# A change to a kernel

A Trainium2 kernel in raw Bass. Each change is traced through the code before it is run; then its result is given, and at the end why.

## The inputs

From the reference program:

~~~python
D_MODEL = 1024
BATCH = 1
SEQ = 512
DEPTH = 1
DEC_BATCH = 8
DEC_SEQ = 4
PAST_LEN = 4096
PAGE_SIZE = 128
C_CONV = D_MODEL
CONF_KERNEL = 31
EXPAND = 2
D_INNER = EXPAND * D_MODEL
HEADDIM = 64
N_HEADS_SSM = D_INNER // HEADDIM
N_GROUPS = 8
HEADS_PER_GROUP = N_HEADS_SSM // N_GROUPS
D_STATE = 128
SSM_CONV = 4
CONV_DIM = D_INNER + 2 * N_GROUPS * D_STATE
CHUNK = 128
D_FF = 4 * D_MODEL
EPS = 1e-6
OFF_CONF = 0
OFF_GATE = OFF_CONF + 2 * C_CONV
OFF_Z = OFF_GATE + 2 * D_MODEL
OFF_XBC = OFF_Z + D_INNER
OFF_DT = OFF_XBC + CONV_DIM
IN_COLS = OFF_DT + N_HEADS_SSM
kernel_name = "hybrid_conformer_ssd_decoder_step"
_drawn_inputs = setup_inputs
def setup_inputs(seed: int = 0) -> dict:
    key = jax.random.key(seed)
    ks = jax.random.split(key, 32)
    f32 = jnp.float32
    def nrm(k, shape, scale):
        return jax.random.normal(k, shape, f32) * scale
    def gain(k, shape):
        return 1.0 + 0.05 * jax.random.normal(k, shape, f32)
    dt0 = jnp.exp(jax.random.uniform(ks[15], (DEPTH, N_HEADS_SSM), f32, np.log(1e-3), np.log(1e-1)))
    dt_bias = dt0 + jnp.log(-jnp.expm1(-dt0))
    return {
        "x_prompt": nrm(ks[0], (BATCH, SEQ, D_MODEL), 1.0),
        "x_sample": nrm(ks[1], (DEC_BATCH, DEC_SEQ, D_MODEL), 1.0),
        "state_conf_conv": nrm(ks[2], (DEPTH, DEC_BATCH, CONF_KERNEL - 1, C_CONV), 1.0),
        "state_ssm_conv": nrm(ks[3], (DEPTH, DEC_BATCH, SSM_CONV - 1, CONV_DIM), 1.0),
        "state_ssm": nrm(ks[4], (DEPTH, DEC_BATCH, N_HEADS_SSM, HEADDIM, D_STATE), 0.5),
        "g_mix": gain(ks[5], (DEPTH, D_MODEL)),
        "w_in": nrm(ks[6], (DEPTH, D_MODEL, IN_COLS), D_MODEL ** -0.5),
        "conf_dw_w": nrm(ks[7], (DEPTH, CONF_KERNEL, C_CONV), CONF_KERNEL ** -0.5),
        "conf_dw_b": nrm(ks[8], (DEPTH, C_CONV), 0.02),
        "conf_ln_g": gain(ks[9], (DEPTH, C_CONV)),
        "conf_ln_b": nrm(ks[10], (DEPTH, C_CONV), 0.02),
        "conf_w_pw": nrm(ks[11], (DEPTH, C_CONV, D_MODEL), C_CONV ** -0.5),
        "conf_b_pw": nrm(ks[12], (DEPTH, D_MODEL), 0.02),
        "ssm_conv_w": nrm(ks[13], (DEPTH, SSM_CONV, CONV_DIM), SSM_CONV ** -0.5),
        "ssm_conv_b": nrm(ks[14], (DEPTH, CONV_DIM), 0.02),
        "ssm_dt_bias": dt_bias,
        "ssm_a_log": jnp.log(jax.random.uniform(ks[16], (DEPTH, N_HEADS_SSM), f32, 1.0, 16.0)),
        "ssm_d": gain(ks[17], (DEPTH, N_HEADS_SSM)),
        "ssm_norm_g": gain(ks[18], (DEPTH, D_INNER)),
        "ssm_w_out": nrm(ks[19], (DEPTH, D_INNER, D_MODEL), D_INNER ** -0.5),
        "w_out": nrm(ks[20], (DEPTH, D_MODEL, D_MODEL), D_MODEL ** -0.5),
        "g_ffn": gain(ks[21], (DEPTH, D_MODEL)),
        "w_up": nrm(ks[22], (DEPTH, D_MODEL, D_FF), D_MODEL ** -0.5),
        "w_down": nrm(ks[23], (DEPTH, D_FF, D_MODEL), D_FF ** -0.5),
        "g_final": gain(ks[24], (D_MODEL,)),
    }
def setup_inputs(seed=0):
    import zlib
    import numpy as np
    out = dict(_drawn_inputs(seed))
    spreads = {}
    factors = {'conf_dw_b': 4.934,
     'conf_ln_g': 3.182,
     'conf_ln_b': 8.0,
     'conf_b_pw': 5.777,
     'ssm_d': 26.115,
     'ssm_norm_g': 3.207}
    for name, (base, spread) in spreads.items():
        noise = np.random.default_rng([zlib.crc32(name.encode()), seed]).standard_normal(out[name].shape)
        drawn = base * np.exp(spread * noise) if base else spread * noise
        out[name] = __import__('jax').numpy.asarray(drawn.astype(out[name].dtype))
    for name, factor in factors.items():
        out[name] = (out[name] * factor).astype(out[name].dtype)
    return out
~~~

## The kernel

This version passes the check below. Parts that the changes do not touch are left out, as marked.

~~~python
from contextlib import ExitStack
import numpy as np
import concourse.bass as bass
from concourse import mybir
F32 = mybir.dt.float32
F32R = mybir.dt.float32r
BF16 = mybir.dt.bfloat16
ALU = mybir.AluOpType
ACT = mybir.ActivationFunctionType
AX = mybir.AxisListType
P = 128
D_MODEL = 1024
KT = D_MODEL // P
SEQ, NSEQ, TDEC = 512, 8, 4
NDEC = NSEQ * TDEC
T = SEQ + NDEC
H2 = T // 2
GROUPS, HPG, HD, NST = 8, 4, 64, 128
HEADS = GROUPS * HPG
CK, SK = 31, 4
CPRE, SPRE = CK - 1, SK - 1
CHUNK = 128
NCH = SEQ // CHUNK
# ... lines 24 to 29 stand in the diff
_at = 0
for _name, _n in [("g_mix", 8), ("conf_w", 8 * CK), ("conf_b", 8), ("ln_g", 8), ("ln_b", 8), ("b_pw", 8),
                  ("ssm_w", 32 * SK), ("ssm_b", 32), ("d_skip", 16), ("norm_g", 16), ("g_ffn", 8),
                  ("g_final", 8)]:
    PARAMS[_name] = (_at, _n)
    _at += _n
NPAR = _at
class Steps:
    def __init__(self, eng, sem):
        self.eng, self.sem, self.base, self.n = eng, sem, 0, 0
    def did(self, ins):
        ins.then_inc(self.sem, 1)
        self.n += 1
        return self.n
    def need(self, step):
        self.eng.wait_ge(self.sem, self.base + step)
# ... lines 46 to 51 left out
def hybrid_layer(nc, x_all, w_all, w_dt, par, dt_par, conf_state, conv_state, ssm_state,
                 y_out, conf_out, conv_out, hp_out, hs_out):
    ctx = ExitStack()
    with ctx:
        def sb(name, shape, dt=F32):
            return ctx.enter_context(nc.sbuf_tensor(name, shape, dt))
        def sem(name):
            return ctx.enter_context(nc.semaphore(name))
        y_dram = nc.dram_tensor("y_scratch", (GROUPS, P, 2, T), F32, kind="Internal").ap()
        cc_dram = nc.dram_tensor("cc_scratch", (GROUPS, P, T), F32, kind="Internal").ap()
        gate_dram = nc.dram_tensor("gate_scratch", (GROUPS, P, 2, T), F32, kind="Internal").ap()
        w_raw = sb("w_raw", [P, 2, KT * BW])
        w_hi = sb("w_hi", [P, 2, KT * BW], F32R)
# ... lines 65 to 73 stand in the diff
        ident_bf = sb("ident_bf", [P, P], BF16)
        mask_bf = sb("mask_bf", [P, P], BF16)
        mask_dec = sb("mask_dec", [NDEC, NDEC], BF16)
        seq_mask = sb("seq_mask", [NDEC, NSEQ])
# ... lines 78 to 85 left out
        exp_last = sb("exp_last", [P, NCH + NSEQ, HEADS])
        pars = sb("pars", [P, NPAR])
# ... lines 88 to 91 left out
        d_cur = sb("d_cur", [P, 4, NDEC])[:, :, :]
        d_z = sb("d_z", [P, 2, NDEC])[:, :, :]
        ARENA = 17920
        arena = sb("arena", [P, ARENA])
        def views(*fields, at=0, space=arena, size=ARENA):
            out = []
            for shape in fields:
                n = int(np.prod(shape))
                v = space[:, at:at + n]
                if len(shape) == 2:
                    v = v.rearrange("p (a b) -> p a b", b=shape[1])
                elif len(shape) == 3:
                    v = v.rearrange("p (a b c) -> p a b c", b=shape[1], c=shape[2])
                out.append(v)
# ... lines 106 to 131 stand in the diff
        (h_sb, x_in, o_sq, o_ssum, o_rstd, f_r, f_v, f_s, o_y), _ = views(
            (KT, T), (2, T), (2, T), (T,), (T,), (2, T), (2, T), (2, T), (2, T))
        psum = [ctx.enter_context(nc.psum_tensor(f"main{s}", [P, 2, 512], F32)) for s in range(2)]
        pt = ctx.enter_context(nc.psum_tensor("pt", [P, 512], F32))
        ps = ctx.enter_context(nc.psum_tensor("ps", [P, 512], F32))
        py = ctx.enter_context(nc.psum_tensor("py", [P, 512], F32))
        ph = ctx.enter_context(nc.psum_tensor("ph", [P, 512], F32))
        def main(t):
            return psum[t % 2][:, :, 0:H2]
        def halves(ap):
            return ap.rearrange("p (a b) -> p a b", a=2)
        def par1(name, i, n=1):
            at, _ = PARAMS[name]
            return pars[:, bass.ds(at + i, n)]
# ... lines 146 to 149 left out
        tile_done = sem("tile_done")
        tile_free = [sem(f"tile_free{s}") for s in range(2)]
# ... lines 152 to 160 left out
        raw_ready, conv4_s, sil_th, sil_ready, dec_saved = (sem(n) for n in (
            "raw_ready", "conv4_s", "sil_th", "sil_ready", "dec_saved"))
        z_act, z_ready, glu_act, glu_ready, cc_ready = (sem(n) for n in (
            "z_act", "z_ready", "glu_act", "glu_ready", "cc_ready"))
        e_psum, e_ready, pt_done, ps_done, decay_ready, m_ready, ys_done, h_ready, y_done = (sem(n) for n in (
# ... lines 166 to 176 left out
        d_off, d_pt, d_ps, d_bn_s, d_dec_s, d_m_s, d_y, d_add, d_r3, d_ycur, d_sq_s, d_ssum_s, d_stat, \
            d_rstd_s, d_yn_s, yn_st, ys_hi, ys_ready, st_in, st_ready, st_st = (sem(n) for n in (
# ... lines 179 to 181 left out
        cc_in, l_stat, l_mean_s, l_xc, l_sq_s, l_ssum_s, l_stat2, l_rstd_s, l_t, l_th_s, l_sil, cc_hi_s, cc_ready2 = (
# ... lines 183 to 194 left out
        def _(sp):
            half = KT // 2
            for i in range(2):
# ... lines 198 to 200 left out
                if i == 0:
                    sp.dma_start(pars[:, :], par).then_inc(par_s, 16)
# ... lines 203 to 212 left out
        def _(pool):
# ... lines 214 to 223 left out
            pool.memset(scan_keep[:, SEQ:T:TDEC], 0.0).then_inc(const_s, 1)
# ... lines 225 to 255 left out
            pool.memset(raw[:, :, 0:SPRE], 0.0).then_inc(const_s, 1)
            pool.memset(gx[:, 0:CPRE], 0.0).then_inc(const_s, 1)
# ... lines 258 to 268 left out
            def conf_prefix(g):
                held(cstate_in, 16 * g + 16)
                pool.tensor_copy(gd[:, :, 0:CPRE], cstate).then_inc(cpre_ready, 1)
                held(cpre_ready, g + 1)
            def save_conv_state(g):
                held(raw_ready, 4 * g + 4)
                pool.tensor_copy(sout[:, :, 0:SPRE], raw[:, :, SEQ:SEQ + SPRE])
                pool.tensor_copy(sout[:, :, SPRE:].rearrange("p a (b c) -> p a b c", c=SPRE),
                                 raw_d[:, :, :, TDEC:TDEC + SPRE]).then_inc(sout_copied, 1)
                pool.wait_ge(sout_copied, g + 1)
                pool.dma_start(conv_out[bass.ds(g, 1), :, :].rearrange("a p n -> p (a n)"),
                               sout.rearrange("p a b -> p (a b)")).then_inc(sout_st, 16)
            def save_conf_state(g):
                held(glu_ready, g + 1)
                pool.tensor_copy(cout[:, 0:CPRE], gx[:, SEQ:SEQ + CPRE])
                pool.tensor_copy(cout[:, CPRE:].rearrange("p (b c) -> p b c", c=CPRE),
                                 gd[:, :, TDEC:TDEC + CPRE]).then_inc(cout_copied, 1)
# ... lines 286 to 288 left out
            def add_cc(p):
                pool.wait_ge(cc_ready, p + 1)
                pool.dma_start(cc_dram[bass.ds(p, 1), :, :].rearrange("a p n -> p (a n)"), ccs).then_inc(cc_st, 16)
                pool.tensor_tensor(cc_sum[:, :], cc_sum[:, :], ccs, ALU.add).then_inc(cc_added, 1)
# ... lines 293 to 298 left out
            def store_hp(p):
                pool.wait_ge(y_done, p + 1)
                pool.dma_start(hp_out[bass.ds(p, 1), :, :].rearrange("a p n -> p (a n)"), h_t).then_inc(ssd_st, 16)
# ... lines 302 to 305 left out
            def store_yn(p):
                pool.wait_ge(d_yn_s, p + 1)
# ... lines 308 to 347 left out
            def store_gates(i):
                for m in range(2):
                    pool.wait_ge(tile_free[m], B_GATES + i + 1)
                    pool.dma_start(gate_dram[i][:, m, :], gates_sb[:, m, :]).then_inc(gates_st[m], 16)
            def load_yn(i):
                pool.dma_start(y_ld[:, i % 2, :, :], y_dram[i]).then_inc(y_in[i % 2], 16)
# ... lines 354 to 358 left out
            pool.wait_ge(sil_ready, 4 * GROUPS)
# ... lines 360 to 383 left out
            for m in range(KT):
                if m >= 2:
                    pool.wait_ge(tile_free[m % 2], B_WOUT + (m - 2) // 2 + 1)
# ... lines 387 to 393 left out
        def _(pe):
            def fill(b, rhs_hi, rhs_lo, t0, m0=0, m1=2):
                bs, be, count = b
                for m in range(m0, m1):
# ... lines 398 to 400 left out
                    if count(t) is not None:
                        pe.wait_ge(tile_free[t % 2], count(t))
                    for hf in range(2):
                        for k in range(KT):
                            at = k * BW + m * P
# ... lines 406 to 409 left out
                    last.then_inc(tile_done, 1)
# ... lines 411 to 422 left out
            for k in range(KT):
                pe.wait_ge(u_ready, k + 1)
                for hf in range(2):
                    for j, (w, x) in enumerate(((wdt_hi, ra_hi), (wdt_hi, ra_lo), (wdt_lo, ra_hi))):
                        last = pe.matmul(psum[0][:, hf, 0:H2], w[:, k * P:(k + 1) * P],
                                         x[:, k, hf * H2:(hf + 1) * H2],
# ... lines 429 to 434 left out
            def ssd_e(p):
                pe.wait_ge(glu_ready, p + 1)
                for j, bank in enumerate((ph, py)):
                    pe.matmul(bank[:, :], pick_pair(p, j), acum_bf[:, 0:SEQ],
                              start=True, stop=True).then_inc(e_psum, 1)
            def ssd_1(c, p):
# ... lines 441 to 447 stand in the diff
                pe.matmul(pt[:, 3 * P:4 * P], sil[:, 2, cs], sil[:, 3, cs], start=True, stop=True)\
                    .then_inc(pt_done, 1)
                for h in range(HPG):
# ... lines 451 to 454 left out
            def ssd_2(c, p):
# ... lines 456 to 462 left out
                for h in range(HPG):
                    pe.matmul(py[(h % 2) * HD:(h % 2 + 1) * HD, (h // 2) * P:(h // 2 + 1) * P],
                              xdt[:, h * HD:(h + 1) * HD], m_t[:, h, :], start=True, stop=True,
                              skip_group_check=True)
                if c:
                    for j in range(2):
                        pe.matmul(py[:, 256 + j * P:256 + (j + 1) * P], h_t[:, j * P:(j + 1) * P], sil[:, 3, cs],
# ... lines 470 to 476 stand in the diff
                    for b in range(NSEQ):
                        tok = slice(TDEC * b, TDEC * (b + 1))
                        last = pe.matmul(py[:, 64 + j * NDEC + TDEC * b:64 + j * NDEC + TDEC * (b + 1)],
                                         st[:, b, j * P:(j + 1) * P], d_cur[:, 3, tok], start=True, stop=True,
                                         skip_group_check=True)
                last.then_inc(d_off, 1)
                for j in range(3):
                    pe.transpose(pt[0:NDEC, j * P:(j + 1) * P], d_cur[:, j, :], ident[:, :])
                pe.matmul(pt[0:NDEC, 384:384 + NDEC], d_cur[:, 2, :], d_cur[:, 3, :], start=True, stop=True)\
                    .then_inc(d_pt, 1)
                for h in range(HPG):
                    pe.matmul(ps[:, h * NDEC:(h + 1) * NDEC], pick_head(g, h),
                              acum_bf[:, SEQ:T], start=(h == 0), stop=False, skip_group_check=True)
                pe.matmul(ps[:, 0:HPG * NDEC], ident_bf[0:NDEC, :],
                          mask_dec[:, :].unsqueeze(1).broadcast_to([NDEC, HPG, NDEC]), start=False, stop=True,
                          skip_group_check=True)
                for j in range(2):
                    last = pe.matmul(ps[:, 128 + j * NDEC:128 + (j + 1) * NDEC],
                                     pick_pair(g, j), acum_bf[:, SEQ:T],
                                     start=True, stop=True, skip_group_check=True)
                last.then_inc(d_ps, 1)
# ... lines 498 to 512 left out
            def decode_end(g):
# ... lines 514 to 517 left out
                pe.matmul(pt[:, 0:NDEC], ones[:, :], d_ssum[:, SEQ:T], start=True, stop=True).then_inc(d_stat, 1)
# ... lines 519 to 611 left out
        def _(act):
            steps = Steps(act, act_c)
            def hi(b, s, turn):
                act.wait_ge(w_in[s], 16 * turn + 16)
                if not isinstance(b, int) or b >= 2:
                    act.wait_ge(tile_done, 2 * b - 2)
                act.activation(w_hi[:, s, :], w_raw[:, s, :], ACT.Copy).then_inc(w_hi_s, 1)
# ... lines 619 to 631 left out
            steps.need(n)
            act.activation(rstd0, rstd0, ACT.Exp, scale=-0.5).then_inc(n_rstd, 1)
            act.wait_ge(wdt_in, 16)
            act.activation(rb_hi[:, :, :].rearrange("p k t -> p (k t)")[:, 0:KT * P], wdt_raw, ACT.Copy)\
                .then_inc(wdt_hi_s, 1)
            for k in range(KT):
                act.wait_ge(n_xn, k + 1)
                act.activation(ra_hi[:, k, :], xn0[:, k % 2, :], ACT.Copy).then_inc(u_hi_s, 1)
# ... lines 640 to 642 left out
            act.activation(halves(dt_v), main(0), ACT.Identity, bias=dt_pars[:, 0:1]).then_inc(dt_act, 1)
# ... lines 644 to 647 left out
            def evac_raw(g, j, m, first):
                i = 2 * j + m
                if i == 0:
# ... lines 651 to 668 stand in the diff
                act.wait_ge(ps_done, NCH * p + c + 1)
                for h in range(HPG):
                    last = act.activation(decay[:, h, :], ps[:, h * P:(h + 1) * P], ACT.Exp,
                                          bias=nacum_nat[:, c, bass.ds(4 * p + h, 1)])
                last.then_inc(decay_ready, 1)
                act.activation(b_nat, pt[:, 2 * P:3 * P], ACT.Copy)
                for to, factor in ((xdt, dt_nat), (wxdt, dtw_nat)):
                    for h in range(HPG):
                        last = act.activation(to[:, h * HD:(h + 1) * HD], pt[:, h * HD:(h + 1) * HD], ACT.Copy,
                                              scale=factor[:, c, bass.ds(4 * p + h, 1)])
                last.then_inc(xb_ready, 1)
            def ssd_e_exp(p):
                for j, bank in enumerate((ph, py)):
                    act.wait_ge(e_psum, 2 * p + j + 1)
                    last = act.activation(e_acc[:, j, :], bank[:, :], ACT.Exp)
                last.then_inc(e_ready, 1)
            def conv01(g):
                act.wait_ge(glu_ready, g + 1)
                act.activation(conv_a, gx[:, 0:SEQ], ACT.Identity, bias=par1("conf_b", g),
                               scale=par1("conf_w", g * CK))
                act.activation(conv_b, gx[:, 1:1 + SEQ], ACT.Copy, scale=par1("conf_w", g * CK + 1))\
                    .then_inc(conv01_s, 1)
            def decode_in(p):
                act.wait_ge(d_pt, p + 1)
                act.wait_ge(d_ps, p + 1)
                act.activation(d_sc[0:NDEC, :], pt[0:NDEC, 384:384 + NDEC], ACT.Copy)
                for h in range(HPG):
                    act.activation(d_decay[0:NDEC, h, :], ps[0:NDEC, h * NDEC:(h + 1) * NDEC], ACT.Exp,
                                   bias=nacum_nat[0:NDEC, NCH, bass.ds(4 * p + h, 1)])
                act.activation(d_e.rearrange("p a b -> p (a b)"), ps[:, 128:128 + 2 * NDEC], ACT.Exp)\
                    .then_inc(d_dec_s, 1)
                for to, factor in ((d_xdt, dt_nat), (d_wxdt, dtw_nat)):
                    for h in range(HPG):
                        act.activation(to[0:NDEC, h * HD:(h + 1) * HD], pt[0:NDEC, h * HD:(h + 1) * HD], ACT.Copy,
                                       scale=factor[0:NDEC, NCH, bass.ds(4 * p + h, 1)])
                for b in range(NSEQ):
                    last = act.activation(d_bm[0:NDEC, b, :], pt[0:NDEC, 2 * P:3 * P], ACT.Copy,
                                          scale=seq_mask[:, b:b + 1])
                last.then_inc(d_bn_s, 1)
            def y_square(p):
                act.wait_ge(d_ycur, p + 1)
                act.activation(d_sq, y_sb, ACT.Square).then_inc(d_sq_s, 1)
            def y_rstd(p):
                act.wait_ge(d_stat, p + 1)
                act.activation(d_rstd[:, 0:SEQ], ps[:, :], ACT.Ln, bias=eps[:, :], scale=1.0 / 256)\
                    .then_inc(y_ln_s, 1)
                act.activation(d_rstd[:, SEQ:T], pt[:, 0:NDEC], ACT.Ln, bias=eps[:, :], scale=1.0 / 256)\
                    .then_inc(y_ln_s, 1)
                act.wait_ge(y_ln_s, 2 * p + 2)
                act.activation(d_rstd, d_rstd, ACT.Exp, scale=-0.5).then_inc(d_rstd_s, 1)
            def group(g, ssd):
                p = g - 1
                for j in range(2):
                    for m in range(2):
                        if ssd:
                            ssd_exps(2 * j + m, p)
                        if ssd and (j, m) == (0, 0):
                            ssd_e_exp(p)
                            conv01(p)
# ... lines 728 to 756 stand in the diff
            act.wait_ge(nat_t, 1)
            for q, dst in enumerate((dt_nat, acum_nat)):
                at = q * (NCH + 1) * HEADS
                steps.did(act.activation(dst[:, 0:NCH, :].rearrange("p c h -> p (c h)"),
                                         ps[:, at:at + NCH * HEADS], ACT.Copy))
                act.activation(dst[0:NDEC, NCH, :], ps[0:NDEC, at + NCH * HEADS:at + (NCH + 1) * HEADS],
                               ACT.Copy).then_inc(nat_copied, 1)
            act.wait_ge(nat_diff, 1)
            act.activation(exp_last[:, :, :].rearrange("p c h -> p (c h)"), py[:, 0:(NCH + NSEQ) * HEADS], ACT.Exp)
# ... lines 766 to 770 left out
            def gate(i, m):
                act.wait_ge(tile_done, 2 * (B_GATES + i) + m + 1)
                if not isinstance(i, int) or i:
                    act.wait_ge(gates_st[m], 16 * i)
                act.activation(halves(gates_sb[:, m, :]), main(m), ACT.Copy).then_inc(tile_free[m], 1)
# ... lines 776 to 783 left out
                gate(c // 2, c % 2)
                if c % 2:
                    hi(B_GATES + 2 + c // 2, c // 2, B_GATES // 2 + 1)
# ... lines 787 to 794 stand in the diff
            def y_high(i, to):
# ... lines 796 to 801 stand in the diff
                    gate(4 + i, m)
                    if m == 0:
                        y_high(i, rb_hi)
            for i in range(4):
                hi_next((B_SSM + i) // 2, i % 2)
                if i == 0:
                    act.wait_ge(tile_done, 2 * B_SSM)
                y_high(4 + i, ra_hi)
                for m in range(2):
                    act.wait_ge(tile_done, 2 * (B_SSM + i) + m + 1)
                    act.activation(halves(b_sum[:, 2 * i + m, :]), main(m), ACT.Copy, scale=0.5)\
                        .then_inc(tile_free[m], 1)
            act.wait_ge(l_stat, 1)
            for hf, bank in enumerate((pt, ps)):
                last = act.activation(l_mean[:, hf * H2:(hf + 1) * H2], bank[:, 0:H2], ACT.Copy,
                                      scale=1.0 / D_MODEL)
            last.then_inc(l_mean_s, 1)
            hi_next(B_SSM // 2 + 2, 0)
            for m in range(KT):
# ... lines 821 to 823 left out
                act.activation(l_sq[:, m % 2, :], xc[:, m, :], ACT.Square).then_inc(l_sq_s, 1)
# ... lines 825 to 827 left out
            for hf, bank in enumerate((py, ph)):
                n = steps.did(act.activation(l_rstd[:, hf * H2:(hf + 1) * H2], bank[:, 0:H2], ACT.Ln,
                                             bias=eps[:, :], scale=1.0 / D_MODEL))
            steps.need(n)
            act.activation(l_rstd, l_rstd, ACT.Exp, scale=-0.5).then_inc(l_rstd_s, 1)
            hi_next(B_SSM // 2 + 3, 0)
            def cc_high(m):
                act.wait_ge(l_sil, m + 1)
# ... lines 836 to 847 stand in the diff
                    hi_next(B_SSM // 2 + 3, 1)
            cc_high(KT - 1)
            for m in range(KT):
                act.wait_ge(g_in_s[m % 2], 16 * (m // 2) + 16)
                act.activation(g_in[:, m % 2, :, :], g_in[:, m % 2, :, :], ACT.Tanh, scale=0.5)
                act.wait_ge(tile_done, 2 * B_PW + m + 1)
                act.activation(halves(pw_a[:, m % 2, :]), main(m), ACT.Identity, bias=par1("b_pw", m), scale=0.5)\
                    .then_inc(tile_free[m % 2], 1)
                if m >= 1:
                    act.wait_ge(p_m, 3 * m)
                    act.activation(ra_hi[:, m - 1, :], pw_m[:, (m - 1) % 2, :], ACT.Copy).then_inc(mg_hi, 1)
# ... lines 859 to 861 left out
            act.activation(ra_hi[:, KT - 1, :], pw_m[:, (KT - 1) % 2, :], ACT.Copy).then_inc(mg_hi, 1)
            for m in range(KT):
                if m % 2 == 0:
                    hi_next((B_WOUT + m // 2) // 2, (m // 2) % 2)
                act.wait_ge(tile_free[m % 2], B_WOUT + m // 2 + 1)
# ... lines 867 to 869 left out
                act.activation(rb_hi[:, m, :], h_sb[:, m, :], ACT.Copy, scale=par1("g_ffn", m)).then_inc(o_act, 1)
            act.wait_ge(o_stat, 1)
            for hf, bank in enumerate((pt, ps)):
                n = steps.did(act.activation(o_rstd[:, hf * H2:(hf + 1) * H2], bank[:, 0:H2], ACT.Ln,
                                             bias=eps[:, :], scale=1.0 / D_MODEL))
            steps.need(n)
            act.activation(o_rstd, o_rstd, ACT.Exp, scale=-0.5).then_inc(o_rstd_s, 1)
            def hidden(i, n):
# ... lines 878 to 881 left out
                act.activation(ra_hi[:, n, :], f_s[:, n % 2, :], ACT.Copy).then_inc(f_hi, 1)
            def quarter(i, last):
                for j in range(4):
                    hi_next(B_FFN // 2 + 4 * i + j // 2, j % 2)
                    for m in range(2):
                        n = 2 * j + m
                        act.wait_ge(tile_done, 2 * B_FFN + 16 * i + n + 1)
                        act.activation(halves(f_r[:, n % 2, :]), main(m), ACT.Relu).then_inc(tile_free[m], 1)
# ... lines 890 to 897 left out
            for m in range(KT):
                act.wait_ge(tile_free[m % 2], NBLOCKS - 3 + m // 2)
# ... lines 900 to 903 left out
            for hf, bank in enumerate((py, ph)):
                n = steps.did(act.activation(o_rstd[:, hf * H2:(hf + 1) * H2], bank[:, 0:H2], ACT.Ln,
                                             bias=eps[:, :], scale=1.0 / D_MODEL))
            steps.need(n)
            act.activation(o_rstd, o_rstd, ACT.Exp, scale=-0.5).then_inc(z_rstd, 1)
        @block.vector
        def _(dve):
            steps = Steps(dve, dve_c)
            def lo(b, s):
                dve.wait_ge(w_hi_s, b + 1)
                dve.tensor_tensor(w_lo[:, s, :], w_raw[:, s, :], fr(w_hi[:, s, :]), ALU.subtract)\
                    .then_inc(w_lo_s, 1)
# ... lines 916 to 924 stand in the diff
            for k in range(KT):
                if k >= 2:
                    dve.wait_ge(u_hi_s, k - 1)
                dve.scalar_tensor_tensor(xn0[:, k % 2, :], x_t[:, k, :], par1("g_mix", k), rstd0, ALU.mult,
# ... lines 929 to 977 left out
            class Conv31:
# ... lines 979 to 982 left out
                def taps(self, n):
                    for k in range(self.k, min(self.k + n, CK)):
                        to = (conv_a, conv_b)[k % 2]
# ... lines 986 to 1020 left out
            def ssd_scores(c, p):
                dve.wait_ge(decay_ready, NCH * p + c + 1)
                dve.tensor_tensor(m_t, decay, scores.unsqueeze(1).broadcast_to([P, HPG, P]), ALU.mult)\
                    .then_inc(m_ready, 1)
            def ssd_state(c, p):
# ... lines 1026 to 1028 left out
                if c == 0:
                    dve.wait_ge(ssd_free, p + 1)
                    steps.did(dve.tensor_copy(y_sb[:, :, cs], y_in_chunk))
                    dve.tensor_copy(h_t, ph[:, 0:256]).then_inc(h_ready, 1)
                else:
                    if c == 1:
                        dve.wait_ge(e_ready, p + 1)
                    n = steps.did(dve.tensor_tensor(y_tmp, py[:, 256:512].rearrange("p (j n) -> p j n", j=2),
                                                    e_acc[:, :, cs], ALU.mult))
                    dve.wait_ge(h_ready, NCH * p + c)
                    n2 = steps.did(dve.tensor_tensor(heads(h_t), heads(h_t), by_head(exp_last, c, p), ALU.mult))
                    steps.need(n)
                    steps.did(dve.tensor_tensor(y_sb[:, :, cs], y_tmp, y_in_chunk, ALU.add))
# ... lines 1042 to 1047 stand in the diff
                                                           par1("d_skip", 2 * p + j), y_sb[:, j, 0:SEQ],
                                                           ALU.mult, ALU.add))
                steps.need(n)
# ... lines 1051 to 1076 stand in the diff
                                  d_sc[0:NDEC, :].unsqueeze(1).broadcast_to([NDEC, HPG, NDEC]), ALU.mult)\
                    .then_inc(d_m_s, 1)
                dve.wait_ge(d_off, p + 1)
                return steps.did(dve.tensor_tensor(
                    st.rearrange("p b (h d) -> p b h d", d=HD), st.rearrange("p b (h d) -> p b h d", d=HD),
                    exp_last[:, NCH:, bass.ds(4 * p, HPG)].unsqueeze(3).broadcast_to([P, NSEQ, HPG, HD]),
                    ALU.mult))
            def state_add(r, bank, done):
                v = st[:, 2 * r:2 * r + 2, :].rearrange("p b n -> p (b n)")
                dve.tensor_tensor(v, v, bank[:, :], ALU.add).then_inc(done, 1)
            def decode_y(p, n_st):
# ... lines 1088 to 1090 left out
                steps.need(n)
                n = steps.did(dve.tensor_tensor(d_tmp, d_tmp, py[:, 0:64].rearrange("p (j n) -> p j n", j=2),
                                                ALU.add))
                steps.need(n)
# ... lines 1095 to 1099 left out
                dve.tensor_tensor(y_sb[:, :, SEQ:T], d_tmp, d_z[:, :, :], ALU.mult).then_inc(d_ycur, 1)
# ... lines 1101 to 1103 left out
            def decode_sum(p):
                dve.wait_ge(d_sq_s, p + 1)
                dve.tensor_tensor(d_ssum, d_sq[:, 0, :], d_sq[:, 1, :], ALU.add).then_inc(d_ssum_s, 1)
# ... lines 1107 to 1109 left out
            def decode_norm(p):
                dve.wait_ge(d_rstd_s, p + 1)
                for j in range(2):
                    ins = dve.scalar_tensor_tensor(d_yn[:, j, :], y_sb[:, j, :], par1("norm_g", 2 * p + j),
                                                   d_rstd, ALU.mult, ALU.mult)
                ins.then_inc(d_yn_s, 1)
            def group(g, ssd):
# ... lines 1117 to 1133 left out
                    dve.wait_ge(const_s, 6)
                    lo(4 * g + 2, 0)
                lo(4 * g + 3, 1)
# ... lines 1137 to 1154 stand in the diff
                    decode_norm(p)
                dve.wait_ge(tile_free[1], 4 * g + 4)
                if ssd:
                    dve.wait_ge(cout_copied, g)
                steps.did(dve.scalar_tensor_tensor(gx[:, CPRE:], zh[:, 1, 0:SEQ], 1.0, zh[:, 0, 0:SEQ], ALU.add,
                                                   ALU.mult))
                dve.scalar_tensor_tensor(gd[:, :, CPRE:], zh[:, 1, SEQ:T].rearrange("p (b t) -> p b t", t=TDEC), 1.0,
                                         zh[:, 0, SEQ:T].rearrange("p (b t) -> p b t", t=TDEC), ALU.add, ALU.mult)\
                    .then_inc(glu_ready, 1)
# ... lines 1164 to 1194 left out
                    lo(B_GATES + 2, 0)
            ssd_y(p)
            lo(B_GATES + 3, 1)
# ... lines 1198 to 1205 stand in the diff
            def y_low(i, hi_part, to):
                for j in range(2):
                    k = (2 * i + j) % KT
                    dve.wait_ge(ys_hi, 2 * i + j + 1)
                    dve.tensor_tensor(to[:, k, :], y_ld[:, i % 2, j, :], fr(hi_part[:, k, :]), ALU.subtract)\
# ... lines 1211 to 1220 left out
            def b_add(i):
                for m in range(2):
                    dve.wait_ge(tile_done, 2 * (B_SSM + 4 + i) + m + 1)
                    v = halves(b_sum[:, 2 * i + m, :])
                    dve.scalar_tensor_tensor(v, main(m), 0.5, v, ALU.mult, ALU.add).then_inc(tile_free[m], 1)
# ... lines 1226 to 1228 left out
            def square_sum(m):
                dve.wait_ge(l_sq_s, m + 1)
                if m == 0:
                    ins = dve.tensor_copy(l_ssum, l_sq[:, 0, :])
                else:
                    dve.wait_ge(l_ssum_s, m)
                    ins = dve.tensor_tensor(l_ssum, l_ssum, l_sq[:, m % 2, :], ALU.add)
                ins.then_inc(l_ssum_s, 1)
            for m in range(KT):
                dve.tensor_tensor(xc[:, m, :], xc[:, m, :], l_mean, ALU.subtract).then_inc(l_xc, 1)
# ... lines 1239 to 1242 left out
                if m == 5:
                    lo_next(B_SSM // 2 + 2, 1)
            square_sum(KT - 1)
# ... lines 1246 to 1255 stand in the diff
                    .then_inc(cc_ready2, 1)
# ... lines 1257 to 1271 stand in the diff
            dve.wait_ge(tile_free[1], B_PW)
            def mg_low(m):
                dve.wait_ge(mg_hi, m + 1)
                dve.tensor_tensor(ra_lo[:, m, :], pw_m[:, m % 2, :], fr(ra_hi[:, m, :]), ALU.subtract)\
                    .then_inc(mg_ready, 1)
            for m in range(KT):
                if m % 2 == 0:
                    lo_next((B_PW + m // 2) // 2, (m // 2) % 2)
                dve.wait_ge(tile_free[m % 2], B_PW + m // 2 + 1)
# ... lines 1281 to 1283 left out
                dve.scalar_tensor_tensor(a, g_in[:, m % 2, 0, :], 1.0, a, ALU.add, ALU.mult).then_inc(p_m, 1)
                dve.scalar_tensor_tensor(o, g_in[:, m % 2, 1, :], 1.0, b_sum[:, m, :], ALU.add, ALU.mult)\
                    .then_inc(p_m, 1)
                dve.wait_ge(p_m, 3 * m + 2)
                dve.tensor_tensor(o, o, a, ALU.add).then_inc(p_m, 1)
# ... lines 1289 to 1291 left out
            def h_low(m):
                dve.wait_ge(o_act, 2 * m + 2)
                if m == 0:
                    ins = dve.tensor_copy(o_ssum, o_sq[:, 0, :])
                else:
                    dve.wait_ge(o_sum_s, m)
                    ins = dve.tensor_tensor(o_ssum, o_ssum, o_sq[:, m % 2, :], ALU.add)
                ins.then_inc(o_sum_s, 1)
                dve.scalar_tensor_tensor(rb_lo[:, m, :], h_sb[:, m, :], par1("g_ffn", m), fr(rb_hi[:, m, :]),
                                         ALU.mult, ALU.subtract).then_inc(hn_ready, 1)
            for m in range(KT):
# ... lines 1303 to 1305 left out
                dve.wait_ge(tile_done, 2 * B_WOUT + m + 1)
                dve.tensor_tensor(halves(h_sb[:, m, :]), main(m), halves(x_in[:, m % 2, :]), ALU.add)\
                    .then_inc(tile_free[m % 2], 1)
# ... lines 1309 to 1312 left out
            def quarter(i, last):
# ... lines 1314 to 1317 left out
                for j in range(4):
                    lo_next(B_FFN // 2 + 4 * i + j // 2, j % 2)
                    for m in range(2):
                        n = 2 * j + m
                        dve.wait_ge(tile_free[m], B_FFN + 8 * i + j + 1)
# ... lines 1323 to 1326 left out
                for j in range(4):
                    if not last or j < 3:
                        lo_next(B_FFN // 2 + 4 * i + 2 + j // 2, j % 2)
                    for m in range(2):
                        n = 2 * j + m
                        dve.wait_ge(tile_done, 2 * B_FFN + 16 * i + 8 + n + 1)
                        v = halves(h_sb[:, n, :])
                        dve.tensor_tensor(v, v, main(m), ALU.add).then_inc(tile_free[m], 1)
# ... lines 1335 to 1338 left out
            dve.wait_ge(tile_free[1], NBLOCKS)
            for m in range(KT):
                if m >= 2:
# ... lines 1342 to 1348 stand in the diff
def _tiles(x, k):
    return x.T.reshape(k, P, -1).transpose(1, 0, 2).reshape(P, -1)
def kernel(**inputs):
# ... lines 1352 to 1415 left out
~~~

## The check

Each version is built for the chip and then run in the instruction-level simulator with its race detector on. The run must end, and the outputs must be finite and agree with the reference within bounds. A version can fail by a data race, a semaphore race, a deadlock, NaN or inf, wrong values, a read of memory that it has not written, or a refusal by the build. The simulator fills memory that was never written with NaN and refuses most reads of bytes that still belong to an earlier tile.

## Change 1, to the kernel above

~~~diff
--- before.py
+++ after.py
@@ -24,6 +24,8 @@
 EPS = 1e-6
 BW = 256
 NBLOCKS = 88
+XW = SPRE + SEQ + NSEQ * (SPRE + TDEC)
+CW = XW - SPRE
 BIG = -1.0e30
 B_GROUP, B_GATES, B_SSM, B_PW, B_WOUT, B_FFN = 0, 32, 40, 48, 52, 56
 PARAMS = {}
@@ -65,9 +67,9 @@
         w_lo = sb("w_lo", [P, 2, KT * BW], F32R)
         ra_hi = sb("ra_hi", [P, KT, T], F32R)
         ra_lo = sb("ra_lo", [P, KT, T], F32R)
+        with nc.sbuf_tensor("dec", [P, 2 * KT * T], F32) as dec:
+            pass
         rb_hi = sb("rb_hi", [P, KT, T], F32R)
-        with nc.sbuf_tensor("dec", [P, KT * T], F32) as dec:
-            pass
         rb_lo = sb("rb_lo", [P, KT, T], F32R)
         ident = sb("ident", [P, P])
         ones = sb("ones", [P, P])
@@ -106,26 +108,29 @@
                 at += n
             assert at <= size, at
             return out, at
-        (raw, raw_d, acc, sil, zs, zh, gx, gd, conv_a, conv_b, ccs, cstate, cout, sstate, sout), ssd_at = views(
-            (4, SPRE + SEQ), (4, NSEQ, SPRE + TDEC), (4, T), (4, T), (2, T), (2, T), (CPRE + SEQ,),
+        (raw, acc, sil, zs, zh, gx, gd, conv_a, conv_b, ccs, cstate, cout, sstate, sout), ssd_at = views(
+            (4, XW), (4, XW), (4, XW), (2, T), (2, T), (CPRE + SEQ,),
             (NSEQ, CPRE + TDEC), (SEQ,), (SEQ,), (T,), (NSEQ, CPRE), (CPRE * (NSEQ + 1),),
             (4, NSEQ, SPRE), (4, SPRE * (NSEQ + 1)))
-        (h_t, xdt, wxdt, b_nat, scores, decay, m_t, y_tmp, e_acc, y_sb, d_bm, d_rstd), _ = views(
+        raw_d, sil_d = (x[:, :, SPRE + SEQ:XW].rearrange("p a (b t) -> p a b t", b=NSEQ)
+                        for x in (raw, sil))
+        sil_d = sil_d[:, :, :, 0:TDEC]
+        (h_t, xdt, wxdt, b_nat, scores, decay, m_t, y_tmp, e_acc, y_sb), ssd_end = views(
             (HPG * HD,), (HPG * HD,), (HPG * HD,), (P,), (P,), (HPG, P), (HPG, P), (2, P), (2, SEQ), (2, T),
-            (NSEQ, P), (T,), at=ssd_at)
+            at=ssd_at)
         d_ssum = e_acc.rearrange("p j n -> p (j n)")[:, 0:T]
         (st, d_sq, d_xdt, d_wxdt, d_bn, d_sc, d_decay, d_m, d_e, d_tmp), _ = views(
             (NSEQ, 256), (2, T), (256,), (256,), (P,), (NDEC,), (HPG, NDEC), (HPG, NDEC), (2, NDEC), (2, NDEC),
-            space=dec, size=KT * T)
+            space=dec, size=2 * KT * T, at=KT * T)
+        (d_bm, d_rstd), _ = views((NSEQ, P), (T,), space=dec, size=KT * T)
         d_yn = d_sq
         (x_t, sq0, rstd0, xn0), norm_end = views((KT, T), (2, T), (T,), (2, T))
         assert norm_end + 1024 <= ssd_at
         wdt_raw = arena[:, norm_end:norm_end + 1024]
         (dt_v, dt_e, dt_z, dt_z2, dt_p, dt_r, dt_t, scan_keep), _ = views(*[(T,)] * 8, at=ssd_at)
         (gates_sb,), _ = views((2, T))
-        (y_ld,), b_at = views((2, 2 * T), at=4 * (SPRE + SEQ) + 4 * NSEQ * (SPRE + TDEC))
+        (y_ld,), b_at = views((2, 2 * T), at=4 * XW)
         y_ld = y_ld.rearrange("p a (j t) -> p a j t", j=2)
-        (l_a, l_th), _ = views((2, T), (2, T))
         (b_sum, xc, l_sq, l_mean, l_ssum, l_rstd, pw_m), _ = views(
             (KT, T), (KT, T), (2, T), (T,), (T,), (T,), (2, T), at=b_at)
         g_in, pw_a = y_ld, l_sq
@@ -441,7 +446,7 @@
                 cs = slice(c * CHUNK, (c + 1) * CHUNK)
                 if c == 0:
                     pe.wait_ge(sil_ready, 4 * p + 4)
-                    pe.wait_ge(dec_saved, 2 * p + 2)
+                    pe.wait_ge(dec_saved, p + 1)
                     pe.wait_ge(nat_ready, 1)
                 for j in range(3):
                     pe.transpose(pt[:, j * P:(j + 1) * P], sil[:, j, cs], ident[:, :])
@@ -470,7 +475,7 @@
                                   start=True, stop=True, skip_group_check=True)
                 pe.matmul(ph[:, 0:256], b_nat, wxdt, start=True, stop=True).then_inc(ys_done, 1)
             def decode_in(g):
-                pe.wait_ge(dec_saved, 2 * g + 2)
+                pe.wait_ge(dec_saved, g + 1)
                 pe.wait_ge(st_in, 16 * g + 16)
                 pe.wait_ge(h_ready, NCH * g + NCH)
                 for j in range(2):
@@ -651,18 +656,18 @@
                     act.wait_ge(par_ready, 1)
                     act.wait_ge(sstate_in, 16 * g + 16)
                     if not first:
-                        act.wait_ge(sil_ready, 4 * g)
                         act.wait_ge(sout_copied, g)
                     act.activation(raw_d[:, :, :, 0:SPRE], sstate, ACT.Copy).then_inc(sstate_used, 1)
                 act.wait_ge(tile_done, 8 * g + i + 1)
                 q = H2 - NDEC
                 act.activation(raw[:, i, SPRE:SPRE + H2], psum[m][:, 0, 0:H2], ACT.Copy)
-                act.activation(raw[:, i, SPRE + H2:], psum[m][:, 1, 0:q], ACT.Copy)
+                act.activation(raw[:, i, SPRE + H2:SPRE + SEQ], psum[m][:, 1, 0:q], ACT.Copy)
                 act.activation(raw_d[:, i, :, SPRE:], psum[m][:, 1, q:H2].rearrange("p (b t) -> p b t", t=TDEC),
-                               ACT.Copy).then_inc(raw_ready, 1)
-                act.activation(halves(acc[:, i, :]), main(m), ACT.Identity,
+                               ACT.Copy).then_inc(tile_free[m], 1)
+                act.wait_ge(tile_free[m], 4 * g + j + 1)
+                act.activation(acc[:, i, 0:CW], raw[:, i, SPRE:], ACT.Identity,
                                bias=par1("ssm_b", 4 * g + i), scale=par1("ssm_w", (4 * g + i) * SK + SK - 1))\
-                    .then_inc(tile_free[m], 1)
+                    .then_inc(raw_ready, 1)
             def ssd_exps(c, p):
                 act.wait_ge(pt_done, NCH * p + c + 1)
                 act.activation(scores, pt[:, 3 * P:4 * P], ACT.Copy)
@@ -728,29 +733,33 @@
                             hi(4 * g + 1, 1, 2 * g)
                         evac_raw(g, j, m, not ssd)
                     hi(4 * g + 2 + j, j % 2, 2 * g + 1)
-                for m in range(2):
-                    if m == 0 and ssd:
-                        act.wait_ge(y_done, g)
-                        act.wait_ge(glu_ready, g)
-                    act.wait_ge(tile_done, 8 * g + 5 + m)
-                    act.activation(zs[:, m, :].rearrange("p (a b) -> p a b", a=2), main(m), ACT.Tanh, scale=0.5)
-                    act.activation(halves(zh[:, m, :]), main(m), ACT.Copy, scale=0.5).then_inc(tile_free[m], 1)
-                    if ssd and m == 0:
-                        decode_in(p)
-                    for i in (2 * m, 2 * m + 1):
-                        act.wait_ge(conv4_s, 4 * g + i + 1)
-                        act.activation(sil[:, i, :], acc[:, i, :], ACT.Tanh).then_inc(sil_th, 1)
+                if ssd:
+                    act.wait_ge(y_done, g)
+                act.wait_ge(tile_done, 8 * g + 5)
+                act.activation(halves(zs[:, 0, :]), main(0), ACT.Copy).then_inc(tile_free[0], 1)
+                if ssd:
+                    decode_in(p)
+                act.wait_ge(tile_free[0], 4 * g + 3)
+                act.activation(zs[:, 0, :], zs[:, 0, :], ACT.Silu)
+                for i in range(4):
+                    act.wait_ge(conv4_s, 4 * g + i + 1)
+                    act.activation(sil[:, i, 0:CW], acc[:, i, 0:CW], ACT.Silu).then_inc(sil_ready, 1)
+                    if i == 1:
+                        act.wait_ge(tile_done, 8 * g + 6)
+                        act.activation(halves(zs[:, 1, :]), main(1), ACT.Silu).then_inc(tile_free[1], 1)
+                if ssd:
+                    y_square(p)
                 hi(4 * g + 4, 0, 2 * g + 2)
                 if ssd:
-                    y_square(p)
-                act.wait_ge(z_ready, g + 1)
+                    act.wait_ge(glu_ready, g)
                 act.wait_ge(tile_done, 8 * g + 7)
                 act.activation(halves(zh[:, 0, :]), main(0), ACT.Copy, scale=0.5).then_inc(tile_free[0], 1)
                 if ssd:
                     y_rstd(p)
                 act.wait_ge(sil_ready, 4 * g + 4)
-                act.activation(d_cur, sil[:, :, SEQ:T], ACT.Copy).then_inc(dec_saved, 1)
-                act.activation(d_z, zs[:, :, SEQ:T], ACT.Copy).then_inc(dec_saved, 1)
+                act.activation(d_cur.rearrange("p a (b t) -> p a b t", b=NSEQ), sil_d, ACT.Copy)\
+                    .then_inc(dec_saved, 1)
+                act.activation(d_z, zs[:, :, SEQ:T], ACT.Copy).then_inc(z_ready, 1)
                 act.wait_ge(tile_done, 8 * g + 8)
                 act.activation(halves(zh[:, 1, :]), main(1), ACT.Tanh, scale=0.5).then_inc(tile_free[1], 1)
             group(0, False)
@@ -787,8 +796,8 @@
             gate(2, 0)
             decode_in(p)
             gate(2, 1)
+            y_square(p)
             hi(B_GATES + 4, 0, B_GATES // 2 + 2)
-            y_square(p)
             gate(3, 0)
             y_rstd(p)
             gate(3, 1)
@@ -796,6 +805,7 @@
                 act.wait_ge(y_in[i % 2], 16 * (i // 2) + 16)
                 for j in range(2):
                     act.activation(to[:, (2 * i + j) % KT, :], y_ld[:, i % 2, j, :], ACT.Copy).then_inc(ys_hi, 1)
+            act.wait_ge(d_yn_s, GROUPS)
             for i in range(4):
                 hi_next((B_GATES + 4 + i) // 2, i % 2)
                 for m in range(2):
@@ -836,12 +846,8 @@
                 act.activation(rb_hi[:, m, :], xc[:, m, :], ACT.Copy).then_inc(cc_hi_s, 1)
             for m in range(KT):
                 act.wait_ge(l_t, m + 1)
-                if m >= 2:
-                    act.wait_ge(l_sil, m - 1)
-                n = steps.did(act.activation(l_a[:, m % 2, :], xc[:, m, :], ACT.Identity,
-                                             bias=par1("ln_b", m), scale=par1("ln_g", m)))
-                steps.need(n)
-                act.activation(l_th[:, m % 2, :], l_a[:, m % 2, :], ACT.Tanh).then_inc(l_th_s, 1)
+                act.activation(xc[:, m, :], xc[:, m, :], ACT.Silu, bias=par1("ln_b", m), scale=par1("ln_g", m))\
+                    .then_inc(l_sil, 1)
                 if m >= 1:
                     cc_high(m - 1)
                 if m == 5:
@@ -916,9 +922,6 @@
             def lo_next(pair, s):
                 lo(2 * pair + 1, 1) if s == 0 else lo(2 * pair + 2, 0)
             dve.wait_ge(par_s, 32)
-            for name in ("ssm_w", "ssm_b", "ln_g", "ln_b"):
-                at, n = PARAMS[name]
-                steps.did(dve.tensor_scalar(pars[:, at:at + n], pars[:, at:at + n], 0.5, None, ALU.mult))
             at, n = PARAMS["b_pw"]
             dve.tensor_scalar(pars[:, at:at + n], pars[:, at:at + n], 0.5, None, ALU.mult).then_inc(par_ready, 1)
             dve.wait_ge(n_rstd, 1)
@@ -1042,6 +1045,7 @@
                     steps.need(n2)
                     dve.tensor_tensor(h_t, h_t, ph[:, 0:256], ALU.add).then_inc(h_ready, 1)
             def ssd_y(p):
+                dve.wait_ge(z_ready, p + 1)
                 steps.need(steps.n)
                 for j in range(2):
                     n = steps.did(dve.scalar_tensor_tensor(y_sb[:, j, 0:SEQ], sil[:, j, 0:SEQ],
@@ -1051,26 +1055,19 @@
                 dve.tensor_tensor(y_sb[:, :, 0:SEQ], y_sb[:, :, 0:SEQ], zs[:, :, 0:SEQ], ALU.mult).then_inc(y_done, 1)
             def conv4(g, pair):
                 tiles = (2 * pair, 2 * pair + 1)
-                for i in tiles:
-                    dve.wait_ge(tile_free[i % 2], 4 * g + i // 2 + 1)
+                dve.wait_ge(raw_ready, 4 * g + 2 * pair + 2)
                 last = {}
                 for k in range(SK - 1):
                     for i in tiles:
                         w = par1("ssm_w", (4 * g + i) * SK + k)
                         if k:
                             steps.need(last[i])
-                        to = acc[:, i, 0:SEQ]
-                        to_d = acc[:, i, SEQ:T].rearrange("p (b t) -> p b t", t=TDEC)
-                        steps.did(dve.scalar_tensor_tensor(to, raw[:, i, k:k + SEQ], w, to, ALU.mult, ALU.add))
-                        ins = dve.scalar_tensor_tensor(to_d, raw_d[:, i, :, k:k + TDEC], w, to_d, ALU.mult, ALU.add)
+                        to = acc[:, i, 0:CW]
+                        ins = dve.scalar_tensor_tensor(to, raw[:, i, k:k + CW], w, to, ALU.mult, ALU.add)
                         if k == SK - 2:
                             ins.then_inc(conv4_s, 1)
                         else:
                             last[i] = steps.did(ins)
-            def silu4(g, i):
-                dve.wait_ge(sil_th, 4 * g + i + 1)
-                dve.scalar_tensor_tensor(sil[:, i, :], sil[:, i, :], 1.0, acc[:, i, :], ALU.add, ALU.mult)\
-                    .then_inc(sil_ready, 1)
             def decode_m(p):
                 dve.wait_ge(d_dec_s, p + 1)
                 dve.tensor_tensor(d_m[0:NDEC], d_decay[0:NDEC],
@@ -1137,18 +1134,11 @@
                 conv4(g, 0)
                 if ssd:
                     n_st = decode_m(p)
-                silu4(g, 0)
-                silu4(g, 1)
                 conv4(g, 1)
                 if ssd:
                     decode_y(p, n_st)
+                    decode_sum(p)
                 lo(4 * g + 4, 0)
-                dve.wait_ge(tile_free[1], 4 * g + 3)
-                dve.scalar_tensor_tensor(zs, zs, 1.0, zh, ALU.add, ALU.mult).then_inc(z_ready, 1)
-                if ssd:
-                    decode_sum(p)
-                for i in (2, 3):
-                    silu4(g, i)
                 if ssd:
                     conv.finish()
                     decode_last(p)
@@ -1198,8 +1188,8 @@
             n_st = decode_m(p)
             conv.taps(CK)
             decode_y(p, n_st)
+            decode_sum(p)
             lo(B_GATES + 4, 0)
-            decode_sum(p)
             conv.finish()
             decode_last(p)
             decode_norm(p)
@@ -1246,10 +1236,6 @@
             b_add(1)
             lo_next(B_SSM // 2 + 3, 0)
             dve.wait_ge(l_rstd_s, 1)
-            def silu_ln(m):
-                dve.wait_ge(l_th_s, m + 1)
-                dve.scalar_tensor_tensor(xc[:, m, :], l_th[:, m % 2, :], 1.0, l_a[:, m % 2, :], ALU.add, ALU.mult)\
-                    .then_inc(l_sil, 1)
             def cc_low(m):
                 dve.wait_ge(cc_hi_s, m + 1)
                 dve.tensor_tensor(rb_lo[:, m, :], xc[:, m, :], fr(rb_hi[:, m, :]), ALU.subtract)\
@@ -1257,15 +1243,12 @@
             for m in range(KT):
                 dve.wait_ge(l_xc, KT)
                 dve.tensor_tensor(xc[:, m, :], xc[:, m, :], l_rstd, ALU.mult).then_inc(l_t, 1)
-                if m >= 1:
-                    silu_ln(m - 1)
                 if m >= 2:
                     cc_low(m - 2)
                 if m == 3:
                     b_add(2)
                 if m == 5:
                     lo_next(B_SSM // 2 + 3, 1)
-            silu_ln(KT - 1)
             cc_low(KT - 2)
             cc_low(KT - 1)
             b_add(3)
@@ -1342,7 +1325,7 @@
                     dve.wait_ge(out_st[m % 2], 16 * (m // 2))
                 dve.scalar_tensor_tensor(o_y[:, m % 2, :], h_sb[:, m, :], par1("g_final", m), o_rstd, ALU.mult,
                                          ALU.mult).then_inc(z_y, 1)
-K_GROUP = 72
+K_GROUP = 60
 def _cols(w, *ranges):
     b = np.concatenate([w[:, a:a + n] for a, n in ranges], axis=1)
     return b.reshape(KT, P, BW).transpose(1, 0, 2).reshape(P, KT * BW)
~~~

### Trace

1. The diff in order.
- Constants: `XW` = 3+512+56 = 571, `CW` = 568.
- `dec` doubles to 2*KT*T and is placed before `rb_hi`.
- `raw`, `acc`, `sil` get rows of `XW`; `raw_d`, `sil_d` become views. `d_bm`, `d_rstd` move into `dec`; `l_a`, `l_th` go.
- PE: `dec_saved` counts 1 per group.
- ACT `evac_raw`: `acc` is made from `raw`; `tile_free` and `raw_ready` swap places; the `sil_ready` wait goes.
- ACT `group`: Silu for `zs` and `sil`, waits moved, `z_ready` on the `d_z` copy.
- ACT tail: `y_square` moved, new `d_yn_s` wait, Silu on `xc`.
- DVE: halving of four parameters goes; `ssd_y` waits `z_ready`; `conv4` is fused; `silu4`, `silu_ln` and the z product go; `decode_sum` moves.
- `K_GROUP` 72 to 60.

2. Indices of the fused convolution. Sequence b occupies raw columns 515+7b to 521+7b: three state columns, then four tokens. `acc[n]` starts as raw[n+3] and adds raw[n+k] for k=0..2. Token t of b is raw column 518+7b+t, so its result is acc column 515+7b+t. `sil_d` starts at 515 with step 7 and takes 0:4: the same column. For b=7, t=3 it is 567, inside 0:568. Columns 512..514 mix prompt and state data and are never used. Is any source column unwritten? Columns 0..2 come from the Pool memset, 3..514 from two copies (272 and 240), 515..570 from `sstate` and the token copy. All are filled.

3. Arena. `raw` ends at 2284, exactly the old raw plus raw_d (2060+224), so `y_ld` and `b_at` = 4460 stay. `acc` ends at 4568, `sil` 6852, `zs` 7940, `zh` 9028, `gx` 9570, `gd` 9842, the convs 10866, `ccs` 11410, `cstate` 11650, `cout` 11920, `sstate` 12016, `sout` 12124. Then `y_sb` ends at 16540, and the eight dt views at 16476, both below 17920. norm_end + 1024 = 8096 is below 12124. Does late data land on live data? `y_ld` covers 2284..4460 in `acc`; Pool waits `sil_ready` at 32, incremented by the last ACT read of `acc`. `xc` now also touches the tail of `zh`, whose last reader, the GLU product, precedes the convolution input it produces.

4. The raw prefix memsets move to 0, 571, 1142, 1713 over `x_t`. Column 1713 is in x_t row 3, formerly 1545 in row 2. The Pool wait before it is in left-out lines; nothing printed shows it too short.

5. `dec` over `rb_hi` and `rb_lo`: 2*4352 floats equals the two tensors. Fields at KT*T stay where `rb_lo` is. `d_bm` and `d_rstd` fall in `rb_hi`. Its earlier content is `wdt_hi`, read by PE before any group tile; ACT first writes `d_bm` in group 1 after those tiles. Its later content is `y_high(i, rb_hi)`. Could that overwrite `d_rstd` while DVE reads it? `act.wait_ge(d_yn_s, GROUPS)` stands before the loop, and `decode_norm` increments once per group, 8 in all. DVE's `decode_last(p)`, consuming the state matmuls, precedes it. Between groups, ACT `decode_in(p)` follows `y_done` >= g, which DVE gives after `decode_norm(p-1)`.

6. `evac_raw`. For g=0, i=0: the token copy raises `tile_free[0]` to 1, ACT waits 4*0+0+1 = 1, then reads raw. For i=3: `tile_free[1]` wait 2. For g=7, j=1: wait 30, after 28 from earlier groups plus two. The counts agree with PE and DVE. The PSUM release follows the last PSUM read. The state-prefix copy is earlier on the same ScalarE, which the Trainium skill describes as a strict FIFO queue, so the wait covers it. The removed `sil_ready` wait protected `acc` and `raw` from DVE; ACT already passed `conv4_s` >= 4g and its own `sil_ready` >= 4g at the end of group g-1. Pool's read of raw is held by `sout_copied` >= g.

7. `conv4` waits `raw_ready` 4g+2 or 4g+4, posted after acc for i=1 or 3. Each k>0 needs `last[i]`, so same-engine read-after-write, which the Trainium skill says the DRAIN does not protect, is covered. The fourth tap reaches ACT through `conv4_s`.

8. `zs`. The m=0 copy increments `tile_free[0]` to 4g+3; ACT waits that before in-place Silu. The overwrite of the old zs and sil is after `y_done` >= g, which also implies the PE reads behind `ys_done`. `zs[:, 1]` is written before the sil rows 2 and 3, so `sil_ready` 4g+4 covers both halves before the `d_z` copy. `z_ready` reaches p+1 there, and `ssd_y(p)` waits for it. `d_z` of g is written after `y_square(p)` saw `d_ycur`, so `decode_y(p)` has read it. `d_cur` is read by PE before `d_pt`, already waited. `zh[:, 0]` is overwritten after `glu_ready` >= g.

9. Does a cycle arise? ACT in group g waits y_done g; DVE needs z_ready g, given at the end of ACT's previous group. ACT `decode_in(p)` precedes the conv4 waits; DVE's conv4(g,0) precedes `decode_m`, whose `d_dec_s` comes from that `decode_in`. ACT then needs conv4_s 4g+3, after `decode_m`. `y_square(p)` needs `d_ycur`, after conv4(g,1). `decode_sum` needs `d_sq_s`, now issued before `hi(4g+4)`, and stands before `lo(4g+4)`: consistent. In the tail, `y_square` comes before `hi(B_GATES+4)` and `decode_sum` before its `lo`, again matched. The `d_yn_s` wait follows `y_rstd`, and `decode_norm` needs nothing ACT issues afterwards in the printed lines.

10. Values. Formerly half-scaled a gave (tanh(a)+1)*a, which is Silu of 2a. With ssm and ln parameters unhalved, Silu gives the same. z was halved explicitly and now is not. `b_pw` keeps its 0.5. In the LN part, ACT waits `l_t`, writes `xc`, raises `l_sil`; `cc_high` waits it and `cc_low` waits `cc_hi_s`. Silu is among ScalarE's functions.

11. `K_GROUP`: conv4 lost the prompt-part `did` for 3 taps by 4 tiles, 12 steps per group; 72-12 = 60. No other `did` in the group changed.

12. New operand shapes: raw_d and sil_d have three free dimensions with steps 571, 7, 1. The Trainium skill gives a 4-D tensor layout, enough for these.

13. Forecast: no fault is established. The riskiest new access is `y_high` writing `rb_hi` over `d_rstd` and `d_bm`, closed by `act.wait_ge(d_yn_s, GROUPS)`. Residual doubt lies in the unprinted Pool wait before the raw memset and in PE's order around decoding.

Verdict before the run: it passes the check (chance of passing: 80 in 100).

### Result

The version passed the check.

## Why change 1 passed

A near version failed with a data race:

~~~text
RaceCondition: Single-core race (core 0)
WRITE(rb_hi) without proper synchronization with prior op READ(dec) which is DVE instruction #758, but this WRITE is only synchronized with DVE instructions through #756.
Prior Instruction I-6590 : DVE TensorScalarPtr out=[dt.float32@dec_set+6944:[[8704, 128], [1, 544]]] in=[dt.float32@arena_set+15996:[[17920, 128], [1, 544]], dt.float32@pars_set+479:[[496, 128], [1, 1]], dt.float32@dec_set+1024:[[8704, 128], [1, 544]]] op0=AluOpType.mult reverse0=False op1=AluOpType.mult reverse1=False apply_transpose=False is_tensor_scalar_addr=False is_scalar_tensor_tensor=True is_tensor_tensor_scan=False negate_second_output=False  update:S[d_yn_s]++1
[cut]
~~~

From that version to this one:

~~~diff
--- before.py
+++ after.py
@@ -806,4 +806,5 @@
                 for j in range(2):
                     act.activation(to[:, (2 * i + j) % KT, :], y_ld[:, i % 2, j, :], ACT.Copy).then_inc(ys_hi, 1)
+            act.wait_ge(d_yn_s, GROUPS)
             for i in range(4):
                 hi_next((B_GATES + 4 + i) // 2, i % 2)
~~~

The change places `dec` over `rb_hi` and `rb_lo` and moves `d_bm` and `d_rstd` to its start. `d_bm` takes floats 0 to 1023 and `d_rstd` floats 1024 to 1567. In `rb_hi`, row 1 covers floats 544 to 1087 and row 2 covers 1088 to 1631, so `y_high(i, rb_hi)` overwrites `d_rstd` in both.

DVE's `decode_norm` reads `d_rstd` until its last instruction, which increments `d_yn_s` once per group. `act.wait_ge(d_yn_s, GROUPS)` therefore holds ACT until the eighth group's reads are done. The waits inside `y_high` are on `y_in`, which counts loads of `y_dram`; in the near version they did not order the reported write.

The near version lacks only that wait. Its message names a READ(dec) by DVE #758 with an input at `dec_set+1024`, size 544, which is `d_rstd`, and `update:S[d_yn_s]++1`. The output at 6944 is `d_yn` row 1. The WRITE(rb_hi) was ordered only with DVE through #756. The writing instruction is not printed; likely it is the ACT copy in `y_high`, into row 1 or 2.

The rule comes from the message: one engine's write must be synchronized with another engine's prior reads of the same bytes, under whichever tensor name. The simulator pass does not settle the chip; not run there.

The trace in hindsight. The forecast was right, and step 5 decided it. It asked whether `y_high` could overwrite `d_rstd` and closed that with `act.wait_ge(d_yn_s, GROUPS)`, the line whose absence gave the race; step 13 ranked the same access as the riskiest.

Recounted: 2*4352 = 8704; `y_sb` ends at 16540, and 16540 - 544 = 15996 matches the message's arena input; one increment in each of 8 groups gives 8.

Step 4 rested on a Pool wait in left-out lines. Step 5 rested on the left-out body of `decode_last`, and step 9 on unprinted ACT lines. The pass settles these doubts for the simulated run only.

To carry over. When a change moves scratch fields into memory shared with another tensor, work out which rows of that tensor they cover. Then check that the first later write to those rows is ordered after all the earlier readers of them, as here by the wait on `d_yn_s`, and does not merely wait for the arrival of the new data.
